# A change to a kernel

A Trainium2 kernel in raw Bass. Each change is traced through the code before it is run; then its result is given, and at the end why.

## The inputs

From the reference program:

~~~python
D_MODEL = 1024
BATCH = 1
SEQ = 512
DEPTH = 1
DEC_BATCH = 8
DEC_SEQ = 4
PAST_LEN = 2048
PAGE_SIZE = 128
LRU_WIDTH = D_MODEL // 2
LRU_BLOCKS = 8
LRU_BLOCK_W = LRU_WIDTH // LRU_BLOCKS
CONV_W = 4
RG_C = 8.0
ATTN_WIDTH = D_MODEL - LRU_WIDTH
HEAD_DIM = 64
N_HEADS = ATTN_WIDTH // HEAD_DIM
IDX_HEADS = 8
IDX_DIM = 64
TOPK_MAX = 256
QBLOCK = 128
D_FF = 4 * D_MODEL
ROPE_THETA = 10000.0
EPS = 1e-6
PROJ_SIZES = (LRU_WIDTH, LRU_WIDTH, ATTN_WIDTH, ATTN_WIDTH, ATTN_WIDTH, IDX_HEADS * IDX_DIM, IDX_DIM, IDX_HEADS)
D_IN_PROJ = sum(PROJ_SIZES)
kernel_name = 'hymba_rglru_dsa_step'
_drawn_inputs = setup_inputs
def setup_inputs(seed: int = 0) -> dict:
    key = jax.random.key(seed)
    ks = jax.random.split(key, 24)
    n_pages = PAST_LEN // PAGE_SIZE
    n_pool = (DEC_BATCH * n_pages * 5) // 4
    nrm = lambda k, shape, s: jax.random.normal(k, shape, jnp.float32) * s
    page_table = jax.random.permutation(ks[0], n_pool)[:DEC_BATCH * n_pages].reshape(DEC_BATCH, n_pages).astype(jnp.int32)
    u = jax.random.uniform(ks[1], (DEPTH, LRU_WIDTH), jnp.float32, 0.9, 0.999)
    a0 = u ** (1.0 / RG_C)
    lam = jnp.log(a0 / (1.0 - a0))
    return {
        'x_prompt': nrm(ks[2], (BATCH, SEQ, D_MODEL), 1.0),
        'x_sample': nrm(ks[3], (DEC_BATCH, DEC_SEQ, D_MODEL), 1.0),
        'cache_k': nrm(ks[4], (DEPTH, n_pool, PAGE_SIZE, N_HEADS, HEAD_DIM), 1.0),
        'cache_v': nrm(ks[5], (DEPTH, n_pool, PAGE_SIZE, N_HEADS, HEAD_DIM), 1.0),
        'cache_kidx': nrm(ks[6], (DEPTH, n_pool, PAGE_SIZE, IDX_DIM), 1.0),
        'state_h': nrm(ks[7], (DEPTH, DEC_BATCH, LRU_WIDTH), 0.5),
        'state_conv': nrm(ks[8], (DEPTH, DEC_BATCH, CONV_W - 1, LRU_WIDTH), 1.0),
        'page_table': page_table,
        'g_pre_mix': 1.0 + nrm(ks[9], (DEPTH, D_MODEL), 0.02),
        'w_in': nrm(ks[10], (DEPTH, D_MODEL, D_IN_PROJ), D_MODEL ** -0.5),
        'conv_w': nrm(ks[11], (DEPTH, CONV_W, LRU_WIDTH), CONV_W ** -0.5),
        'conv_b': nrm(ks[12], (DEPTH, LRU_WIDTH), 0.01),
        'w_a': nrm(ks[13], (DEPTH, LRU_BLOCKS, LRU_BLOCK_W, LRU_BLOCK_W), LRU_BLOCK_W ** -0.5),
        'b_a': nrm(ks[14], (DEPTH, LRU_WIDTH), 0.01),
        'w_i': nrm(ks[15], (DEPTH, LRU_BLOCKS, LRU_BLOCK_W, LRU_BLOCK_W), LRU_BLOCK_W ** -0.5),
        'b_i': nrm(ks[16], (DEPTH, LRU_WIDTH), 0.01),
        'lam': lam,
        'w_out': nrm(ks[17], (DEPTH, D_MODEL, D_MODEL), D_MODEL ** -0.5),
        'g_post_mix': 1.0 + nrm(ks[18], (DEPTH, D_MODEL), 0.02),
        'g_pre_ffn': 1.0 + nrm(ks[19], (DEPTH, D_MODEL), 0.02),
        'w_ff1': nrm(ks[20], (DEPTH, D_MODEL, D_FF), D_MODEL ** -0.5),
        'w_ff2': nrm(ks[21], (DEPTH, D_FF, D_MODEL), D_FF ** -0.5),
        'g_post_ffn': 1.0 + nrm(ks[22], (DEPTH, D_MODEL), 0.02),
    }
def setup_inputs(seed=0):
    import zlib
    import numpy as np
    out = dict(_drawn_inputs(seed))
    spreads = {}
    factors = {'b_a': 22.439, 'b_i': 8.0, 'g_post_mix': 10.704, 'g_pre_ffn': 39.181, 'g_post_ffn': 58.803}
    for name, (base, spread) in spreads.items():
        noise = np.random.default_rng([zlib.crc32(name.encode()), seed]).standard_normal(out[name].shape)
        drawn = base * np.exp(spread * noise) if base else spread * noise
        out[name] = __import__('jax').numpy.asarray(drawn.astype(out[name].dtype))
    for name, factor in factors.items():
        out[name] = (out[name] * factor).astype(out[name].dtype)
    return out
~~~

## The kernel

This version passes the check below. Parts that the changes do not touch are left out, as marked.

~~~python
from contextlib import ExitStack
import concourse.bass as bass
from concourse import mybir
P = 128
F32 = mybir.dt.float32
F32R = mybir.dt.float32r
I32 = mybir.dt.int32
ALU = mybir.AluOpType
ACT = mybir.ActivationFunctionType
AX_X = mybir.AxisListType.X
D_MODEL = 1024
SEQ = 512
# ... lines 13 to 49 left out
PIECE = KT * P
AHEAD = 3
HT = FT // 2
KH = KT // 2
BLOCK = PIECE // 2
LATE = ("S2", "S1", "S3", "S4", "A22")
SUMS = ("S2", "S4")
VALUES = ("T2", "T1", "T3", "T4", "B22")
SECOND = ("M6", "M5", "M7", "M4", "M3")
def done(name, j):
    if name in ("M1", "M2"):
        return 2 * j + (1 if name == "M1" else 2)
    return 2 * HT + 5 * j + SECOND.index(name) + 1
# ... lines 63 to 86 left out
def build(nc, xT_d, par_d, w_in_d, w_value_d, w_kw_d, w_out_d, w_mlp_d, wgate_d, ck_d, cv_d, ci_d, steps_d, pages_d,
          ident_d, rope_d, causal_d, ind_d, newmask_d, keyoff_d, yT_d, kT_d, v_d, kiT_d, lru_d):
    with ExitStack() as ctx:
        def sb(name, shape, dt=F32):
            return ctx.enter_context(nc.sbuf_tensor(name, shape, dt))
        def sem(name):
            return ctx.enter_context(nc.semaphore(name))
# ... lines 94 to 104 left out
        wring = region("wring", [P, 2, 4096])
        arena = region("arena", [P, 17872])
        scp = region("scp", [P, 1152])
# ... lines 108 to 110 left out
        hn_lo = over("hn_lo", [P, KT, NT], "regQ", 0)
        h_rest = over("h_rest", [P, 2 * FT, HALF], "arena", 0)
        value3 = over("value3", [P, 2 * KT, HALF], "regM", 0)
        value4 = over("value4", [P, KT, HALF], "lx", NT)
        raw_at = (("scp", 0), ("wring", 4096), ("wring", 4096 + PIECE), ("wring", 0))
        hi_at = (("qbd", 0), ("wring", 4096 + 2 * PIECE), ("wring", 4096 + 3 * PIECE), ("wring", PIECE))
        w_raw = [over(f"w_raw{s}", [P, PIECE], *raw_at[s], dt=F32) for s in range(4)]
        w_lo = [over(f"w_lo{s}", [P, PIECE], *raw_at[s]) for s in range(4)]
        w_hi = [over(f"w_hi{s}", [P, PIECE], *hi_at[s]) for s in range(4)]
        nh_low = over("nh_low", [P, 4, NT], "regM", 4 * NT)
        nh_high = over("nh_high", [P, 4, NT], "arena", 17864 - 4 * NT)
        nh_lo = over("nh_lo", [P, KT, NT], "regR", 0)
        x_hi = [over(f"x_hi{m}", [P, KT, P], "wring", 4096 + m * PIECE) for m in range(CT)]
        x_lo = [over(f"x_lo{m}", [P, KT, P], "wring", m * PIECE) for m in range(CT)]
        mix_lo = over("mix_lo", [P, KT, NT], "regM", 0)
        mix_low = over("mix_low", [P, CT, NT], "arena", 12960)
        mix_high = [over("mix_high0", [P, CT, HALF], "lx", NT), over("mix_high1", [P, CT, HALF], "arena", 3 * 2048)]
        wo_at = [("qbd", 0)] + [("arena", m * PIECE) for m in range(6)] + [("arena", 17864 - PIECE)]
        wo_hi = [over(f"wo_hi{m}", [P, KT, P], *wo_at[m]) for m in range(KT)]
        def mix_hi(k, hf):
            return mix_low[:, k, hf * HALF:(hf + 1) * HALF] if k < CT else mix_high[hf][:, k - CT, :]
        def wo_lo(m):
            return (x_lo if m < CT else x_hi)[m % CT]
        def nh_hi(k):
            return nh_low[:, k, :] if k < 4 else nh_high[:, k - 4, :]
        smask = over("smask", [P, ROW], "arena", 3 * 2048 + 2 * ROW)
        kwrow = sb("kwrow", [P, 5, 72])
        wgate = region("wgate", [P, 2, CT, P])
        ident = sb("ident", [P, P])
        averager = sb("averager", [P, P])
        causal = sb("causal", [P, P])
        ind = sb("ind", [P, GRP, P])
        ind_r = sb("ind_r", [P, GRP, P], F32R)
        wT = sb("wT", [NS, GRP, P])
        wm = sb("wm", [P, GRP, NS])
        newmask = sb("newmask", [P, NS])
        par = sb("par", [P, NPAR])
        keyoff = sb("keyoff", [P, 1])
# ... lines 149 to 155 stand in the diff
        s3_at = [("wring", 2 * PIECE + BLOCK), ("kw_diag", 0), ("wring", 5 * PIECE + BLOCK)]
        places = {"S2": a11_at, "S4": a12_at, "S3": s3_at, "A22": a22_at, "S1": s1_at}
        b_raw = {b: [over(f"{b}_raw{i}", [P, BLOCK], *at, dt=F32) for i, at in enumerate(ats)] for b, ats in places.items()}
        b_lo = {b: [over(f"{b}_lo{i}", [P, BLOCK], *at) for i, at in enumerate(ats)] for b, ats in places.items()}
        hi_places = {"S2": [("qbd", 0), ("wring", 6 * PIECE + BLOCK)], "S1": [("qbd", BLOCK), ("wring", 0)],
                     "S3": [("wring", 4 * PIECE), ("wring", BLOCK)], "S4": [("wring", 4 * PIECE + BLOCK), ("wring", PIECE)],
# ... lines 162 to 167 stand in the diff
        top = sb("top", [P, TOPK_S])
        least = sb("least", [P, 1])
        counts = sb("counts", [P, 2])
        counts4 = sb("counts4", [NS, CHUNKS, 2])
        room4 = sb("room4", [NS, CHUNKS])
        room = sb("room", [P, 1])
        pack = sb("pack", [P, CT, 36])
        sp = sb("sp", [P, 8 * CT])
        eps = sb("eps", [P, 1])
        root_eps = sb("root_eps", [P, 1])
        steps = sb("steps", [1, KSTEPS * 4], I32)
        stat = sb("stat", [P, 4, 4])
        sstat = sb("sstat", [P, GRP, 8])
        def tiles(region, n=KT):
            return region[:, 0:n * NT].rearrange("p (k t) -> p k t", t=NT)
        xT = tiles(regX)
        hnT = tiles(regR)
        mixT = tiles(regM)
        sqT = tiles(regQ)
        xgT = tiles(regM)
        cos_r, sin_r, rstd_in = (regQ[:, i * NT:(i + 1) * NT] for i in range(4, 7))
        oT = tiles(regR)
        fT = tiles(regM)
        qiT, qT = (regQ[:, i * CT * NT:(i + 1) * CT * NT].rearrange("p (k t) -> p k t", t=NT) for i in range(2))
        S = regX[:, 0:GRP * NKEY].rearrange("p (g c) -> p g c", g=GRP)
        R = regM[:, 0:GRP * NKEY].rearrange("p (g c) -> p g c", g=GRP)
        spare = regM[:, 0:4 * NT]
        lists = spare[0:NS, 0:CHUNKS * TOPK_S].rearrange("q (c i) -> q c i", c=CHUNKS)
        merged = [spare[0:NS, (4 + 2 * i) * TOPK_S:(6 + 2 * i) * TOPK_S] for i in range(2)]
        above, upto = spare[:, 0:ROW], spare[:, ROW:2 * ROW]
        at = 0
        def carve(n):
            nonlocal at
            at += n
            return arena[:, at - n:at]
        kv = carve(3 * 2048).rearrange("p (s b c) -> p s b c", s=3, b=4)
        k_slot = [kv[:, 2], regQ[:, 0:2048].rearrange("p (b c) -> p b c", b=4), kv[:, 0], kv[:, 1]]
        v_slot = [kv[:, 2], kv[:, 0], kv[:, 1], regX[:, 0:2048].rearrange("p (b c) -> p b c", b=4)]
# ... lines 206 to 248 left out
        w_tile = [[wring[:, s, m * PIECE:(m + 1) * PIECE].rearrange("p (k c) -> p k c", k=KT) for m in range(CT)] for s in range(2)]
        w_value = wring[:, 1, :].rearrange("p (k c) -> p k c", k=KT)
# ... lines 251 to 349 left out
        piece_in = [sem(f"piece_in{s}") for s in range(4)]
# ... lines 351 to 358 left out
        prod_mm = sem("prod_mm")
# ... lines 360 to 365 left out
        a11_in = [sem(f"a11_in{i}") for i in range(2)]
        late_in = [sem(f"late_in{i}") for i in range(2)]
        s1_base = [sem(f"s1_base{i}") for i in range(2)]
        s3_base = [sem(f"s3_base{i}") for i in range(2)]
# ... lines 370 to 377 left out
        def a_block(name, j):
            return w_mlp_d[j + (HT if name in ("A21", "A22") else 0)][:, slice(0, BLOCK) if name in ("A11", "A21") else slice(BLOCK, PIECE)]
# ... lines 380 to 388 left out
        block = ctx.enter_context(nc.Block())
        N_CONST = 8
        def load_tiles(eng, block, tiles):
            slot = TILE_SLOT[block]
            src = w_out_d[(block - OUT0) * CT:(block - OUT0 + 1) * CT] if block >= OUT0 else w_in_d[block * CT:(block + 1) * CT]
            for m in tiles:
                eng.dma_start(wring[:, slot, m * PIECE:(m + 1) * PIECE], src[m]).then_inc(w_in[slot][m], 16)
        @block.sync
        def _(eng):
# ... lines 398 to 410 left out
            eng.dma_start(wgate[:, :, :, :], wgate_d).then_inc(const_in, 16)
            load_tiles(eng, Q, range(CT))
            page_regs = [eng.alloc_register(f"page{b4}") for b4 in range(4)]
            def stream(s, slot, landed, table, freed, uses):
                eng.load(page_regs, steps[0:1, bass.ds(s * 4, 4)])
                page = [eng.snap(r, min_val=0, max_val=NPOOL - 1) for r in page_regs]
                if freed is not None:
                    eng.wait_ge(freed, uses)
                for b4 in range(4):
                    eng.dma_start(slot[:, b4, :], table[bass.ds(page[b4], 1), :, :].rearrange("a p c -> p (a c)")).then_inc(landed, 16)
            def keys(s, slot, freed, uses):
                stream(s, k_slot[slot], kv_in[slot], ck_d, freed, uses)
            def values(s, slot, freed, uses):
                stream(s, v_slot[slot], v_in[slot], cv_d, freed, uses)
            def index_keys(j):
                eng.load(page_regs, steps[0:1, j * 4:(j + 1) * 4])
                rows, cols = HD * (j // 8), P * (j % 8)
                for b4 in range(4):
                    page = eng.snap(page_regs[b4], min_val=0, max_val=NPOOL - 1)
                    eng.dma_start(kidxT[0][rows:rows + HD, b4, cols:cols + P],
                                  ci_d[bass.ds(page, 1), :, :].rearrange("a d k -> (a d) k")).then_inc(kidx_in[0], 16)
            eng.wait_ge(steps_in, 16)
            for j in range(NPG):
                index_keys(j)
            keys(0, 0, None, 0)
            eng.wait_ge(qis_rd, 1)
            keys(1, 1, pi_mm, 24)
            keys(2, 2, kd_mm, 5)
            keys(3, 3, kd_mm, 5)
            with eng.Fori(0, KSTEPS // SLOTS - 1) as i:
                for j in range(SLOTS):
                    keys(i * SLOTS + (SLOTS + j), j, k_mm, i * SLOTS + (j + 1))
            values(0, 0, k_mm, KSTEPS - 3)
            values(1, 1, k_mm, KSTEPS - 1)
            values(2, 2, k_mm, KSTEPS)
            values(3, 3, st_tr, 5)
            with eng.Fori(0, KSTEPS // SLOTS - 1) as i:
                for j in range(SLOTS):
                    values(i * SLOTS + (SLOTS + j), j, v_mm, i * SLOTS + (j + 1))
# ... lines 450 to 456 stand in the diff
            eng.wait_ge(gemm_mm, E_WO + 13)
            piece(1, 1)
            piece(2, 2)
            eng.wait_ge(gemm_mm, E_WO + 16)
            piece(3, 3)
            for n in range(4, HT):
# ... lines 463 to 473 stand in the diff
            eng.wait_ge(prod_mm, done("M2", 14))
            load("A22", 1)
# ... lines 476 to 486 stand in the diff
                    load("S1", j + 3)
                    eng.wait_ge(prod_mm, done("M7", j))
                    load("S3", j + 3)
# ... lines 490 to 496 stand in the diff
            eng.wait_ge(prod_mm, done("M3", HT - 1))
            piece(3, FT + 3)
            for i in range(4, 2 * FT):
                eng.wait_ge(piece_mm, i - 3)
                piece(i % 4, FT + i % FT)
            for k in range(KT):
                eng.wait_ge(y_rd, KT + k + 1)
                eng.dma_start(yT_d[:, k, half_cols[1]], xT[:, k, half_cols[1]]).then_inc(stored, 16)
            eng.wait_ge(state_stored, 16 * 4)
            eng.wait_ge(ki_stored, 16)
            eng.wait_ge(first_stored, 16 * KT)
            eng.wait_ge(stored, 16 * KT)
        ci_rows = ci_d.rearrange("n d k -> (n d) k")
        @block.gpsimd
        def _(eng):
            steps = [0]
            def link(ins):
                steps[0] += 1
                ins.then_inc(pool_step, 1)
                eng.wait_ge(pool_step, steps[0])
            def gather(dst, rows, index, landed):
                eng.indirect_dma_start(dst, None, rows, bass.IndirectOffsetOnAxis(ap=index, axis=0)).then_inc(landed, 16)
            nc.gpsimd.memset(pTp_at[:, 0:512], 0.0)
            nc.gpsimd.memset(qbd[:, :, :, :], 0.0)
            nc.gpsimd.memset(xl[:, :, 0:3], 0.0).then_inc(zero_rd, 1)
            nc.gpsimd.memset(scs[0:P - NS, CHUNK:ROW], OUT_OF_REACH).then_inc(pad_rd, 1)
            eng.wait_ge(rows_rd, 1)
            def index_keys(first, last):
                for n in range(first, last):
                    b4, j = n // 8, n % 8
                    gather(kidxT[1][:, b4, j * P:(j + 1) * P], ci_rows, row_i[:, b4, j:j + 1], kidx_in[1])
            eng.wait_ge(xg_even, KT // 2)
            eng.wait_ge(sq_pair, KT // 2)
            index_keys(0, 4)
            def rope(t, out, parts=P):
                r, w = raw[0:parts, t % 2, :], swp[0:parts, t % 2, :]
                eng.wait_ge(gemm_ev, 2 * t + 2)
# ... lines 534 to 557 left out
            for m in range(CT):
                eng.dma_start(wring[:, 0, m * PIECE:(m + 1) * PIECE], w_out_d[m]).then_inc(out_in[m], 16)
# ... lines 560 to 569 left out
            def sum1(n):
                eng.wait_ge(s1_base[n % 2], 16 * (n // 2 + 1))
                eng.dma_start(b_raw["S1"][place("S1", n)][:, :], a_block("A21", n), accum_op=ALU.add).then_inc(s1_in[n % 2], 16)
            def sum3(n):
                eng.wait_ge(neg_rd, n + 1)
                eng.dma_start(b_raw["S3"][place("S3", n)][:, :], a_block("A21", n), accum_op=ALU.add).then_inc(s3_in[n % 2], 16)
# ... lines 576 to 581 left out
        @block.scalar
        def _(eng):
# ... lines 584 to 663 left out
            eng.dma_start(wring[:, 1, :], w_value_d).then_inc(w_value_in, 16)
# ... lines 665 to 675 left out
            def round_weights(block, m):
                eng.wait_ge(w_in[0][m], 16 * TILE_SLOT[:block + 1].count(0))
                if block == XL and m < 3:
                    eng.wait_ge(v_piece, m + 1)
                elif block == XL:
# ... lines 681 to 845 left out
                if u >= 2:
                    transposed_out(u - 2)
                if u in (11, 14, 17, 20):
                    round_recurrent((u - 11) // 3)
                if u == 23:
                    round_output_weights(0)
                if 29 <= u < 33:
                    round_heads(0, u - 29)
            load_tiles(eng, OUT1, range(CT))
            round_output_weights(1)
            round_output_weights(2)
            def sample_heads_out():
                for g in range(GRP):
                    eng.wait_ge(so_tr, g + 1)
                    for m in range(CT):
                        for hh in range(2):
                            h = 2 * m + hh
                            src = bank[6 + g][HD * hh:HD * hh + HD, m * P:(m + 1) * P].rearrange("p (b h t) -> p b h t", b=4, h=NH)[:, :, h, :]
                            dst = mixT[HD * hh:HD * hh + HD, 4 + m, SEQ + 16 * g:SEQ + 16 * g + 16].rearrange("p (b t) -> p b t", b=4)
                            last = nc.scalar.copy(dst, src)
                    last.then_inc(so_ev, 1)
            def mixer_out(hf, i):
                src = gemm_out(E_WO + KT * hf + i)
                m = OUT_ORDER[hf][i]
                c = half_cols[hf]
                nc.scalar.activation(oT[:, m, c], src[:, 0:HALF], ACT.Identity, scale=par[:, G_POST_MIX + m:G_POST_MIX + m + 1])
                nc.scalar.activation(sqT[:, m, c], src[:, 0:HALF], ACT.Square).then_inc(gemm_ev, 1)
            def residual_squares(hf, tiles_):
                for k in tiles_:
                    eng.wait_ge(x1_rd, hf * KT + k + 1)
                    nc.scalar.activation(sqT[:, k, half_cols[hf]], xT[:, k, half_cols[hf]], ACT.Square).then_inc(sq_rd, 1)
            def round_input(hf, tiles_):
                for k in tiles_:
                    eng.wait_ge(hn_f, hf * KT + k + 1)
                    nc.scalar.copy(hn_hi[:, k, half_cols[hf]], hn_f32[hf][:, k, :]).then_inc(hn_hi_rd, 1)
            def round_piece(n):
                eng.wait_ge(piece_in[n % 4], 16 * (n // 4 + 1))
                if n >= 4:
# ... lines 884 to 890 stand in the diff
            for m in range(KT):
                mixer_out(0, m)
                if m == 0:
                    round_output_weights(3)
                    sample_heads_out()
                    round_output_weights(4)
                if m == 1:
                    nc.scalar.activation(root_eps[:, :], eps[:, :], ACT.Sqrt)
                    round_output_weights(5)
                    round_heads(1, 0)
                    round_heads(1, 1)
                if m == 2:
                    round_output_weights(6)
                    round_heads(1, 2)
                    round_heads(1, 3)
                if m == 3:
                    round_output_weights(7)
            root_mean_square("mix0")
            mixer_out(1, 0)
            residual_squares(0, range(0, 4))
            mixer_out(1, 1)
            residual_squares(0, range(4, KT))
            mixer_out(1, 2)
            round_piece(0)
            root_mean_square("x0")
            mixer_out(1, 3)
            mixer_out(1, 4)
            round_input(0, range(0, 4))
            mixer_out(1, 5)
            round_input(0, range(4, KT))
            mixer_out(1, 6)
            round_piece(1)
            mixer_out(1, 7)
            round_piece(2)
            def keep_m1(j):
                eng.wait_ge(prod_mm, done("M1", j))
                nc.scalar.copy(m1[:, j, :], bank[2 * (j % 3)][:, 0:HALF]).then_inc(m1_rd, 1)
            def hidden(r, name, j):
                h = {"C11": h11, "C21": h21, "C22": h22, "C12": h12}[name][:, j, :]
                eng.wait_ge(c_rd, added(name, j))
                nc.scalar.activation(relu_t[:, r % 2, :], h, ACT.Relu).then_inc(mlp_ev, 1)
                eng.wait_ge(mlp_ev, r + 1)
                nc.scalar.activation(h, relu_t[:, r % 2, :], ACT.Square).then_inc(h_rd, 1)
            def late_hidden(name, j):
                hidden(HT + 3 * j + ("C21", "C22", "C12").index(name), name, j)
            def negate(n):
                eng.wait_ge(s3_base[n % 2], 16 * (n // 2 + 1))
                a = b_raw["S3"][place("S3", n)][:, :]
                nc.scalar.activation(a, a, ACT.Identity, scale=-1.0).then_inc(neg_rd, 1)
            def round_values(name, first, last):
                for k in range(first, last):
                    if name == "B22":
                        eng.wait_ge(hn_f, 2 * KT)
                    else:
                        eng.wait_ge(t_rd, 4 * k + ("T1", "T2", "T3", "T4").index(name) + 1)
                    nc.scalar.copy(value_hi(name, k), value_f32(name, k)).then_inc(hn_hi_rd, 1)
# ... lines 947 to 952 stand in the diff
                    eng.wait_ge(prod_mm, done({"S2": "M6", "S3": "M7", "S1": "M5", "A22": "M4", "S4": "M3"}[name], n - 2))
                elif n == 1:
                    eng.wait_ge(prod_mm, done("M2", 13 if name == "S2" else 15))
                else:
                    eng.wait_ge(prod_mm, done("M2", 12 if name in ("S2", "S1") else 13))
                nc.scalar.copy(b_hi[name][n % 2][:, :], b_raw[name][place(name, n)][:, :]).then_inc(w_hi_rd, 1)
            def round_hidden(half, k):
                nc.scalar.copy(h_hi(k), h_all[:, hidden_tile_at(half, k), :]).then_inc(h_hi_rd, 1)
            def output(half, m):
                c = half_cols[half]
                eng.wait_ge(piece_mm, half * FT + 4 * m + 4)
                src = bank[m % 4]
                nc.scalar.activation(sqO[:, m, :], src[:, 0:HALF], ACT.Square)
                nc.scalar.activation(fT[:, m, c], src[:, 0:HALF], ACT.Identity, scale=par[:, G_POST_FFN + m:G_POST_FFN + m + 1]).then_inc(mlp_ev, 1)
            eng.wait_ge(state_stored, 16 * 4)
            for j in range(HT):
                if j in (3, 4):
                    residual_squares(1, range(3 * j - 9, 3 * j - 6))
                if j == 5:
                    residual_squares(1, range(6, KT))
                keep_m1(j)
                if j + AHEAD < HT:
                    round_piece(j + AHEAD)
                if j == 0:
                    root_mean_square("mix1")
                if j == 7:
                    root_mean_square("x1")
                if j == 8:
                    negate(0)
                if 10 <= j < 14:
                    round_values("T2", j - 10, j - 9)
                    round_values("T1", j - 10, j - 9)
                if j == 12:
                    negate(1)
                if j == 14:
                    round_block("S2", 0)
                    round_block("S1", 0)
                    round_values("T3", 0, 2)
                if j == 15:
                    round_block("S3", 0)
                    round_values("T3", 2, KH)
                    round_block("S4", 0)
                if j >= 2:
                    hidden(j - 2, "C11", j - 2)
            round_values("T4", 0, KH)
            hidden(HT - 2, "C11", HT - 2)
            round_values("B22", 0, KH)
            hidden(HT - 1, "C11", HT - 1)
# ... lines 1001 to 1024 stand in the diff
            eng.wait_ge(prod_mm, done("M5", HT - 1))
            eng.wait_ge(h_rd, HT + 3 * (HT - 1) + 1)
            for k in range(HT, HT + KT):
                round_hidden(0, k)
            late_hidden("C22", HT - 1)
            round_last_piece(2)
            for k in range(HT + KT, FT):
                round_hidden(0, k)
            late_hidden("C12", HT - 1)
            eng.wait_ge(h_rd, HIDDEN)
            for half in range(2):
                for i in range(FT):
                    n = half * FT + i
                    if half == 1 and i == 3:
                        root_mean_square("mlp0")
                    if i % 4 == 3:
                        output(half, i // 4)
                    if n + AHEAD < 2 * FT:
                        round_last_piece(n + AHEAD)
                    if half == 0 and i >= FT - 4:
                        p = i - FT + 4
                        eng.wait_ge(piece_mm, n + 1)
                        for k in range(p * KT, (p + 1) * KT):
                            round_hidden(1, k)
            root_mean_square("mlp1")
        @block.vector
        def _(eng):
            steps = [0]
            vec = nc.vector
            def link(ins):
                steps[0] += 1
                ins.then_inc(dve_step, 1)
                eng.wait_ge(dve_step, steps[0])
            vec.memset(eps[:, :], EPS)
            vec.memset(averager[:, :], 1.0 / D_MODEL).then_inc(averager_rd, 1)
            eng.wait_ge(par_in, 16)
            for k in range(1, KT, 2):
# ... lines 1062 to 1119 left out
            for u in range(24):
                n, h = u // NH + 1, u % NH
                nk = P * (n + 1)
                acc = scp[:, SCP_AT[n]:SCP_AT[n] + nk]
# ... lines 1124 to 1131 left out
            for n in range(1, QB):
                last = scp[:, SCP_AT[n] + n * P:SCP_AT[n] + (n + 1) * P]
                link(vec.tensor_tensor(last, last, causal[:, :], ALU.add))
            link(vec.tensor_copy(work_p, scp[:, :]))
# ... lines 1136 to 1143 left out
            link(vec.tensor_tensor(work_p, work_p, scp[:, :], ALU.not_equal))
            vec.tensor_scalar(scp[:, :], work_p, -OUT_OF_REACH, OUT_OF_REACH, ALU.mult, ALU.add).then_inc(pmask_rd, 1)
# ... lines 1146 to 1303 left out
            def masked(u):
                n, h = u // NH, u % NH
                nk = P * (n + 1)
                mask = causal[:, :] if n == 0 else scp[:, SCP_AT[n]:SCP_AT[n] + nk]
# ... lines 1308 to 1339 left out
                    pair_out((u - 6) // 2)
                if u in (13, 16, 19, 22):
                    rest_of_recurrent((u - 13) // 3)
                if u == 25:
                    rest_of_output_weights(0)
                if 32 <= u < 36:
                    rest_of_heads(0, u - 32)
            sample_out(1)
            for m in range(1, KT):
                rest_of_output_weights(m)
                if m >= CT:
                    rest_of_heads(1, m - CT)
            eng.wait_ge(x_again, 16)
            def rest_of_piece(n):
                eng.wait_ge(w_hi_rd, n + 1)
                vec.tensor_tensor(w_lo[n % 4][:, :], w_raw[n % 4][:, :], w_hi[n % 4][:, :].bitcast(F32), ALU.subtract).then_inc(w_lo_rd, 1)
            def rest_of_input(hf, k):
                c = half_cols[hf]
                eng.wait_ge(hn_hi_rd, hf * KT + k + 1)
                vec.tensor_tensor(hn_lo[:, k, c], hn_f32[hf][:, k, :], hn_hi[:, k, c].bitcast(F32), ALU.subtract).then_inc(hn_lo_rd, 1)
            def values(k):
                b11, b21 = (hn_f32[0][:, i + k, :] for i in (0, KH))
                b12, b22 = (hn_f32[1][:, i + k, :] for i in (0, KH))
                eng.wait_ge(hn_f, KT + 2 * k + 2)
                vec.tensor_tensor(b11, b12, b11, ALU.subtract).then_inc(t_rd, 1)
                eng.wait_ge(t_rd, 4 * k + 1)
                vec.tensor_tensor(t2[:, k, :], b22, b11, ALU.subtract).then_inc(t_rd, 1)
                vec.tensor_tensor(b12, b12, b22, ALU.subtract).then_inc(t_rd, 1)
                eng.wait_ge(t_rd, 4 * k + 2)
                vec.tensor_tensor(b21, b21, t2[:, k, :], ALU.subtract).then_inc(t_rd, 1)
            def rest_of_values(name, first=0, last=KH):
                for k in range(first, last):
                    eng.wait_ge(hn_hi_rd, split_value(name, k))
                    vec.tensor_tensor(value_lo(name, k), value_f32(name, k), value_hi(name, k).bitcast(F32), ALU.subtract).then_inc(hn_lo_rd, 1)
            def weights(name, n):
                return b_raw[name][place(name, n)][:, :]
            def s2(n):
                eng.wait_ge(a11_in[n % 2], 16 * (n // 2 + 1))
# ... lines 1378 to 1384 stand in the diff
                eng.wait_ge(w_hi_rd, split_block(name, n))
                vec.tensor_tensor(b_lo[name][place(name, n)][:, :], weights(name, n), b_hi[name][n % 2][:, :].bitcast(F32),
                                  ALU.subtract).then_inc(w_lo_rd, 1)
            def add(name, j):
                bank_of, dst, src = {"C11": ("M2", h11, m1), "U1": ("M6", h12, m1), "U2": ("M7", h22, h12), "T": ("M5", h12, h12),
                                     "C21": ("M4", h21, h22), "C22": ("M5", h22, h22), "C12": ("M3", h12, h12)}[name]
                eng.wait_ge(prod_mm, done(bank_of, j))
                if name == "C11":
                    eng.wait_ge(m1_rd, j + 1)
                else:
                    before = {"U1": ("C11", HT - 1), "U2": ("U1", j), "T": ("U1", j), "C21": ("U2", j), "C22": ("U2", j), "C12": ("T", j)}[name]
                    eng.wait_ge(c_rd, added(*before))
                b = bank[2 * (j % 3) + 1 if name == "C11" else late_bank(bank_of, j)]
                vec.tensor_tensor(dst[:, j, :], b[:, 0:HALF], src[:, j, :], ALU.add).then_inc(c_rd, 1)
            def sum_of_squares(hf, landed, counts, first=1, last=KT, order=OUT_ORDER[0]):
                c, total = half_cols[hf], order[0]
                for k in range(first, last):
                    eng.wait_ge(landed, counts + k + 1)
                    ins = vec.tensor_tensor(sqT[:, total, c], sqT[:, total, c], sqT[:, order[k], c], ALU.add)
                    if k < KT - 1:
                        link(ins)
                if last == KT:
                    ins.then_inc(sum_rd, 1)
            def sum_of_output(half, k):
                eng.wait_ge(mlp_ev, HIDDEN + half * KT + k + 1)
                ins = vec.tensor_tensor(sqO[:, 0, :], sqO[:, 0, :], sqO[:, k, :], ALU.add)
                if k < KT - 1:
                    link(ins)
                else:
                    ins.then_inc(sum_rd, 1)
            def mark(ins):
                steps[0] += 1
                ins.then_inc(dve_step, 1)
                return steps[0]
            def residuals_and_squares(hf):
                c = half_cols[hf]
                total = sqT[:, 0, c]
                for k in range(KT + 3):
# ... lines 1423 to 1460 left out
            def rest_of_last_piece(i):
                eng.wait_ge(w_hi_rd, SPLIT + i + 1)
                vec.tensor_tensor(w_lo[i % 4][:, :], w_raw[i % 4][:, :], w_hi[i % 4][:, :].bitcast(F32), ALU.subtract).then_inc(w_lo_rd, 1)
# ... lines 1464 to 1482 left out
            for j in range(HT):
# ... lines 1484 to 1499 left out
                    s2(0)
                    s4(0)
                if j == 7:
                    inverse_rms("x1")
                if 7 <= j < 11:
                    normalized_input(1, j - 7)
                    normalized_input(1, KH + j - 7)
                    values(j - 7)
                if j + AHEAD < HT:
                    rest_of_piece(j + AHEAD)
                if 9 <= j < 13:
                    rest_of_values("T2", j - 9, j - 8)
                    rest_of_values("T1", j - 9, j - 8)
                if j == 13:
                    rest_of_block("S2", 0)
                    rest_of_block("S1", 0)
                    rest_of_values("T3", 0, 2)
                if j == 14:
                    rest_of_block("S3", 0)
                    rest_of_values("T3", 2, KH)
                    rest_of_block("S4", 0)
                if j == 15:
                    rest_of_values("T4")
            add("C11", HT - 1)
            for j in range(HT):
                n = j + 1
                if j >= 1:
                    add("C21", j - 1)
                    add("C22", j - 1)
                if n < HT:
                    s2(n)
                if j >= 1:
                    add("C12", j - 1)
                else:
                    rest_of_values("B22")
                if n < HT:
                    s4(n)
                rest_of_block("A22", j)
# ... lines 1538 to 1551 stand in the diff
            add("C22", HT - 1)
            for k in range(HT, HT + KT):
                rest_of_hidden(0, k)
            add("C12", HT - 1)
            rest_of_last_piece(2)
            for k in range(HT + KT, FT):
                rest_of_hidden(0, k)
            for half in range(2):
                for i in range(FT):
                    n = half * FT + i
                    if half == 1:
                        if i == 5:
                            inverse_rms("mlp0")
                        if 6 <= i < 14:
                            final(0, i - 6)
                    if i % 4 == 3 and i > 3:
                        sum_of_output(half, i // 4)
                    if n + AHEAD < 2 * FT:
                        rest_of_last_piece(n + AHEAD)
                    if half == 0 and i >= FT - 4:
                        p = i - FT + 4
                        for k in range(p * KT, (p + 1) * KT):
                            rest_of_hidden(1, k)
            inverse_rms("mlp1")
            last_results()
        @block.tensor
        def _(eng):
            pe = nc.tensor
            def mean_square(norm, squares, k, first=0):
                for b, c in zip(NORMS[NORM[norm]][1], half_cols):
                    if b is not None:
                        ins = pe.matmul(bank[b][:, 0:HALF], averager[:, :], squares[:, k, c], start=(k == first), stop=(k == KT - 1))
                if k == KT - 1:
                    ins.then_inc(ssq_mm, 1)
            def slot_free(e):
                if e >= 4:
                    eng.wait_ge(gemm_ev, e - 3)
            def product(e, hf, lhs, rhs, parts=P, ready=None, middle=None):
# ... lines 1590 to 1601 left out
            def weights(block, m):
                slot = TILE_SLOT[block]
                if block == OUT0:
                    eng.wait_ge(out_in[m], 16)
                    return w_tile[slot][m]
                eng.wait_ge(w_in[slot][m], 16 * TILE_SLOT[:block + 1].count(slot))
# ... lines 1608 to 1641 left out
            for u in range(0, 24, 2):
# ... lines 1643 to 1646 left out
                elif u == 2:
# ... lines 1648 to 1681 left out
            def key_scores(s):
# ... lines 1683 to 1686 left out
                elif s == 0:
# ... lines 1688 to 1694 left out
            def lru_gate(c, u):
# ... lines 1696 to 1703 left out
                pe.matmul(bank[6 + n % 2][:, 0:HALF], wgate[:, u // 2, c, :], xcs[c % 2][:, hf * HALF:(hf + 1) * HALF],
                          start=True, stop=True).then_inc(lg_mm, 1)
            def half_product(block, e, hf, m, middle=None):
                w = weights(block, m)
# ... lines 1708 to 1716 left out
            def value_tile(i):
                j, e = V_ORDER[i], E_V + i
                slot_free(e)
                for k in range(KT):
# ... lines 1721 to 1726 left out
                    if j < 4 and k % 2 == 1:
                        if k == KT - 1:
                            ins.then_inc(gemm_mm, 1)
                        elif i == 4:
# ... lines 1731 to 1747 left out
            def sample_mask(n):
# ... lines 1749 to 1753 left out
                elif n >= 2:
# ... lines 1755 to 1758 left out
            def sample_transposes(n):
# ... lines 1760 to 1764 left out
                elif n == 5:
                    eng.wait_ge(sm_ev, 10)
                elif n > 5:
                    eng.wait_ge(st_ev, n)
                elif n >= 2:
# ... lines 1770 to 1807 left out
            def split_half(block, first_e, m, hf, middle=None):
                p, e = (block - XL) * CT + m, first_e + 2 * m + hf
# ... lines 1810 to 1887 left out
            def att_transposes(u):
# ... lines 1889 to 1892 left out
                elif u == 0:
# ... lines 1894 to 1909 left out
            for u in range(ATT_UNITS + 5):
# ... lines 1911 to 1918 left out
                elif u % 3 == 1 and MID_VALUES + 1 + u // 3 < KSTEPS:
# ... lines 1920 to 1941 left out
            def mixer_product(e, hf, m, opening):
# ... lines 1943 to 1945 left out
                for k in range(KT):
                    if opening and (hf, k) == (0, 0):
                        eng.wait_ge(mix_lo_rd, CT)
                    elif opening and k >= CT:
# ... lines 1950 to 1973 left out
            def product(b, lhs_hi, lhs_lo, rhs_hi, rhs_lo, ready=None):
# ... lines 1975 to 1980 left out
                ins.then_inc(prod_mm, 1)
            def first_product(second, j):
                s, c = j % 4, half_cols[0]
                cols = slice(BLOCK * second, BLOCK * second + BLOCK)
# ... lines 1985 to 1993 left out
            def late_product(name, j):
                block, value = {"M6": ("S2", "T2"), "M5": ("S1", "T1"), "M7": ("S3", "T3"), "M4": ("A22", "T4"), "M3": ("S4", "B22")}[name]
                eng.wait_ge(w_lo_rd, split_block(block, j))
# ... lines 1997 to 2004 left out
                product(late_bank(name, j), b_hi[block][j % 2][:, :], b_lo[block][place(block, j)][:, :], lambda k: value_hi(value, k),
# ... lines 2006 to 2022 left out
            for j in range(HT):
                late_product("M6", j)
                late_product("M5", j)
# ... lines 2026 to 2039 left out
def kernel(x_prompt, x_sample, cache_k, cache_v, cache_kidx, state_h, state_conv, page_table, g_pre_mix, w_in, conv_w,
# ... lines 2041 to 2063 left out
    w2 = a["w2"][0].reshape(4, KT, P, KT, P).transpose(3, 0, 2, 1, 4).reshape(FT, P, PIECE)
    w_mlp = np.concatenate([w1, w2], axis=0)
    w_kw = wi[:, 3072:3144].reshape(KT, P, 72).transpose(1, 0, 2)
    wgate = np.zeros((P, 2, CT, P), f4)
    for n, w in enumerate((a["w_a"][0], a["w_i"][0])):
        for j in range(8):
            o = HD * (j % 2)
            wgate[o:o + HD, n, j // 2, o:o + HD] = w[j]
# ... lines 2072 to 2088 left out
    arrays = {
        "xT": xT, "par": par, "w_in": w_in_tiles, "w_value": blocks(part["v"], 512)[0], "w_kw": w_kw, "w_out": blocks(a["w_out"][0], P),
        "w_mlp": w_mlp, "wgate": wgate,
# ... lines 2092 to 2113 left out
~~~

## The check

Each version is built for the chip and then run in the instruction-level simulator with its race detector on. The run must end, and the outputs must be finite and agree with the reference within bounds. A version can fail by a data race, a semaphore race, a deadlock, NaN or inf, wrong values, a read of memory that it has not written, or a refusal by the build. The simulator fills memory that was never written with NaN and refuses most reads of bytes that still belong to an earlier tile.

## Change 1, to the kernel above

~~~diff
--- before.py
+++ after.py
@@ -149,7 +149,7 @@
         pages = sb("pages", [P, 4, NPG // 2], I32)
         row_i = sb("row_i", [P, 4, NPG // 2], I32)
         kw_diag = region("kw_diag", [P, KT * 72])
-        a11_at = [("wring", 3 * PIECE), ("scp", 0)]
+        a11_at = [("wring", 3 * PIECE), ("scp", 0), ("wgate", BLOCK)]
         a12_at = [("wgate", 0), ("scp", BLOCK), ("wring", 7 * PIECE)]
         a22_at = [("wring", 3 * PIECE + BLOCK), ("wring", 7 * PIECE + BLOCK)]
         s1_at = [("wring", 2 * PIECE), ("wgate", BLOCK), ("wring", 5 * PIECE)]
@@ -162,6 +162,8 @@
                      "A22": [("wring", 6 * PIECE), ("wring", PIECE + BLOCK)]}
         b_hi = {b: [over(f"{b}_hi{i}", [P, BLOCK], *at) for i, at in enumerate(ats)] for b, ats in hi_places.items()}
         def place(name, n):
+            if name == "S2":
+                return 2 if n == HT - 1 else n % 2
             return n % len(places[name])
         wkw = kw_diag[:, :].rearrange("p (k c) -> p k c", k=KT)
         m8 = sb("m8", [P, 3, 8])
@@ -450,7 +452,7 @@
             def piece(s, n):
                 eng.dma_start(w_raw[s][:, :], w_mlp_d[n]).then_inc(piece_in[s], 16)
             def load(name, n):
-                block, landed = {"S2": ("A11", a11_in), "S4": ("A12", late_in), "A22": ("A22", late_in), "S1": ("A22", s1_base), "S3": ("A11", s3_base)}[name]
+                block, landed = {"S2": ("A11", a11_in), "S4": ("A12", late_in), "A22": ("A22", piece_in), "S1": ("A22", s1_base), "S3": ("A11", s3_base)}[name]
                 eng.dma_start(b_raw[name][place(name, n)][:, :], a_block(block, n)).then_inc(landed[n % 2], 16)
             eng.wait_ge(pa_m, ATT_UNITS)
             piece(0, 0)
@@ -463,11 +465,12 @@
                 eng.wait_ge(prod_mm, done("M2", n - 4))
                 piece(n % 4, n)
                 if n == 4:
-                    for name in ("S1", "S3", "S2", "S4", "A22"):
+                    for name in ("S1", "S3", "S2", "S4"):
                         load(name, 0)
                 if n == 6:
                     load("S1", 1)
                     load("S3", 1)
+            load("A22", 0)
             eng.wait_ge(prod_mm, done("M2", 12))
             load("S2", 1)
             load("S4", 1)
@@ -476,11 +479,13 @@
             eng.wait_ge(w_sum_rd, summed("S2", 0))
             load("S1", 2)
             load("S3", 2)
-            for j in range(HT):
+            for j in range(HT - 2):
                 eng.wait_ge(prod_mm, done("M6", j))
                 if j + 2 < HT:
+                    load("S4", j + 2)
+                    if j + 2 == HT - 1:
+                        eng.wait_ge(prod_mm, done("M5", j))
                     load("S2", j + 2)
-                    load("S4", j + 2)
                 if j + 3 < HT:
                     eng.wait_ge(w_sum_rd, summed("S2", j + 1))
                     eng.wait_ge(prod_mm, done("M5", j))
@@ -490,7 +495,9 @@
                 if j + 2 < HT:
                     eng.wait_ge(prod_mm, done("M4", j))
                     load("A22", j + 2)
+            eng.wait_ge(prod_mm, done("M5", HT - 2))
             piece(0, FT)
+            eng.wait_ge(prod_mm, done("M6", HT - 1))
             piece(1, FT + 1)
             eng.wait_ge(prod_mm, done("M4", HT - 1))
             piece(2, FT + 2)
@@ -884,7 +891,7 @@
                     eng.wait_ge(prod_mm, done("M2", n - 4))
                 nc.scalar.copy(w_hi[n % 4][:, :], w_raw[n % 4][:, :]).then_inc(w_hi_rd, 1)
             def round_last_piece(i):
-                eng.wait_ge(piece_in[i % 4], 16 * (4 + i // 4 + 1))
+                eng.wait_ge(piece_in[i % 4], 16 * ((HT // 4 if i % 4 >= 2 else HT // 4 + HT // 2) + i // 4 + 1))
                 if i >= 4:
                     eng.wait_ge(piece_mm, i - 3)
                 nc.scalar.copy(w_hi[i % 4][:, :], w_raw[i % 4][:, :]).then_inc(w_hi_rd, 1)
@@ -947,6 +954,8 @@
             def round_block(name, n):
                 if name == "S3":
                     eng.wait_ge(s3_in[n % 2], 16 * (n // 2 + 1))
+                elif name == "A22":
+                    eng.wait_ge(piece_in[n % 2], 16 * (HT // 4 + n // 2 + 1))
                 else:
                     eng.wait_ge(w_sum_rd, summed("S2" if name in ("S1", "S2") else "S4", n))
                 if n >= 2:
@@ -1001,24 +1010,25 @@
             for j in range(HT):
                 n = j + 1
                 round_block("A22", j)
+                if n == HT:
+                    round_last_piece(0)
                 if j >= 1:
                     late_hidden("C21", j - 1)
                 if n < HT:
                     round_block("S2", n)
+                    round_block("S1", n)
                 if j + 2 < HT:
                     negate(j + 2)
                 if j >= 1:
                     late_hidden("C22", j - 1)
                 if n < HT:
-                    round_block("S1", n)
+                    round_block("S3", n)
+                else:
+                    round_last_piece(1)
                 if j >= 1:
                     late_hidden("C12", j - 1)
                 if n < HT:
-                    round_block("S3", n)
                     round_block("S4", n)
-                else:
-                    round_last_piece(0)
-                    round_last_piece(1)
                 eng.wait_ge(h_rd, j + 1)
                 round_hidden(0, j)
             late_hidden("C21", HT - 1)
@@ -1378,7 +1388,7 @@
                 eng.wait_ge(s1_in[n % 2], 16 * (n // 2 + 1))
                 vec.tensor_tensor(weights("S2", n), weights("S1", n), weights("S2", n), ALU.subtract).then_inc(w_sum_rd, 1)
             def s4(n):
-                eng.wait_ge(late_in[n % 2], 32 * (n // 2 + 1))
+                eng.wait_ge(late_in[n % 2], 16 * (n // 2 + 1))
                 eng.wait_ge(w_sum_rd, summed("S2", n))
                 vec.tensor_tensor(weights("S4", n), weights("S4", n), weights("S2", n), ALU.subtract).then_inc(w_sum_rd, 1)
             def rest_of_block(name, n):
@@ -1538,14 +1548,15 @@
                 if n < HT:
                     rest_of_block("S2", n)
                     rest_of_block("S1", n)
-                    rest_of_block("S3", n)
+                else:
+                    rest_of_last_piece(0)
                 add("U1", j)
                 if n < HT:
+                    rest_of_block("S3", n)
                     rest_of_block("S4", n)
                 add("U2", j)
                 add("T", j)
                 if n == HT:
-                    rest_of_last_piece(0)
                     rest_of_last_piece(1)
                 rest_of_hidden(0, j)
             add("C21", HT - 1)
~~~

### Trace

1. The diff, in order.
 - `a11_at` gains a third place, ("wgate", BLOCK); `place("S2", n)` returns 2 only for n = HT-1.
 - `load` moves A22's semaphore from `late_in` to `piece_in`, indexed n % 2.
 - `load("A22", 0)` moves from the n == 4 group to just after the piece loop.
 - The sync loop now runs to HT-2. It loads S4 before S2, and the last S2 also waits for M5(j).
 - `piece(0, FT)` waits for M5(HT-2); `piece(1, FT+1)` waits for M6(HT-1).
 - `round_last_piece` and `round_block("A22")` get new `piece_in` counts. The scalar order of S1, S3 and last pieces changes.
 - `s4` waits 16 per use instead of 32. Vector's `rest_of_block("S3")` and `rest_of_last_piece(0)` move.

2. Constants. P = 128 and D_MODEL = 1024 give KT = 8, PIECE = 1024, BLOCK = 512, FT = 32, HT = 16. `wgate` holds 2*4*128 = 1024 columns, so columns 512 to 1023 fit the third S2 place exactly. `wring` has 8192 columns.

3. Third S2 place. S1 place 1 is the same bytes and holds S1(1), S1(4), ..., S1(13); S1(15) is at place 0. Does S2(15) overwrite S1(13) too early? At j = 13 sync waits for `done("M5", 13)`, and M5(13) is the PE product reading S1(13)'s low part. Its split and `s2(13)` precede that product. S1(16) does not exist. Closed by the `j + 2 == HT - 1` wait.

4. S4 and S2 order. S4(j+2) at place (j+2) % 3 replaces S4(j-1); the wait for M6(j) follows M3(j-1) in PE order. S2(j+2) for j < 13 replaces S2(j), freed by M6(j). Both hold.

5. Bytes of the early last pieces. `w_raw0` is scp 0 to 1023, which held S2(13) and S4(13). S2(15) is now in wgate and S4(15) is at place 0. M5(14) comes after M3(13), so scp is free. `w_hi0` is qbd 0 to 1023, holding the high parts of S2(14) and S1(14), read by M6(14) and M5(14); that wait covers both. `w_raw1` is wring 4096 to 5119, the high parts of S3(14) and S4(14), and M6(15) follows M3(14). `w_hi1` is 6144 to 7167: A22(14)'s high part, and S2(15)'s, read by M6(15). The memory is free in every case.

6. Split counters. Scalar still rounds A22(j), S2(n), S1(n), S3(n), S4(n), with pieces 0 and 1 after A22(15). Vector produces low parts in the same order. So `split_block` counts keep their meaning.

7. Waiting cycles. Scalar at j = 15 waits for piece 0 (after M5(14)) and later piece 1 (after M6(15)). M6(15) needs S2(15)'s low part, issued by Vector at j = 14. Vector at j = 15 reaches `rest_of_last_piece(0)` before `add("U1", 15)`, needing only scalar's first piece. The bank-reuse waits of `late_product` are left out; the printed lines show no cycle.

8. Counts on `piece_in`. Pieces 0 to 15 give each semaphore four uses, 64. A22 adds eight uses to each of `piece_in[0]` and `piece_in[1]`. A22(0) expects 16*(4+0+1) = 80, A22(14) expects 16*(4+7+1) = 192, last piece 0 expects 16*(4+8+0+1) = 208, and last piece 2 expects 80. The totals are consistent. `s4(0)` waits for 16 on `late_in[0]`, now fed by S4 alone: S4(0) gives 16 and S4(2) gives 32. Right as well.

9. Can two DMAs be in flight on one `piece_in` while something waits for the first? Originally `piece(n % 4, n)` waited for `done("M2", n - 4)`, so the previous user had landed and been consumed. Now take A22(0):
 - piece 12 is issued after M2(8), raising `piece_in[0]` from 48 to 64;
 - pieces 13, 14 and 15 follow, the last after M2(11);
 - `load("A22", 0)` follows at once, with no wait of its own, also incrementing `piece_in[0]`;
 - the wait for M2(12) stands after it.
 Scalar's `round_piece(12)` waits for `piece_in[0] >= 16 * (12 // 4 + 1)` = 64.

10. Does M2(11) imply that piece 12 landed? M2(11) uses piece 11, rounded by scalar at j = 8. The banks of M1(11) and M2(11) are those of j = 8, emptied by `keep_m1(8)` and C11(8). Scalar rounds piece 12 at j = 9, after `keep_m1(9)`. Vector splits it at j = 9 as well. The full bodies of `first_product` and Vector's early loop are left out, but no printed line makes M2(11) need piece 12. Both DMAs may therefore be outstanding.

11. Does the common sync queue order them? The Trainium skill, "DMA: Bandwidth & Descriptors", says completion is not FIFO per issuing engine, that a DMA's 16 increments come from engines finishing independently, and that two in-flight DMAs on one semaphore can let the earlier wait pass before its data lands. So `>= 64` can be met by increments of A22(0), and `nc.scalar.copy(w_hi[0]...)` can read piece 12 early. The suspicion holds.

12. Remaining uses. A22(1) is issued after M2(14), so piece 13 has landed: safe. A22(j+2) waits for M4(j), which read A22(j): safe. `piece(0, FT)` waits for M5(14), but M5 precedes M4 within a trip ("M6", "M5", "M7", "M4", "M3"), and A22(14) was issued after M4(12). Nothing printed proves A22(14) landed, so its wait for 192 can be met by piece 0's increments. `piece(1, FT+1)` after M6(15) has the same gap against A22(15) on `piece_in[1]`. These two repeat the fault of step 9.

13. Weighing. The memory places, totals and split order hold up. The `piece_in` semaphores, however, receive increments from unordered DMAs while scalar waits for the first one: A22(0) against piece 12, then last piece 0 against A22(14), then last piece 1 against A22(15). The missing order exists in the program whatever the timing, and the wait for 64 is met first. The data race behind it depends on that same ambiguous wait. The forecast is a semaphore race, reported at `piece_in[0]`.

Verdict before the run: it fails with a semaphore race (chance of passing: 12 in 100).

### Result

The version failed with a semaphore race.

~~~text
SemaphoreRace: SP (I-1229) increments semaphore 219:piece_in0 from 64 to 80 and is not ordered after Activation (I-2769)'s wait for it >= 64, which can be met by SP (I-1222) (incremented it to 64) and also by this update: on hardware the wait may pass after either.
~~~

## Trying a fix

Step 9 found it: SP's I-1229, 64 to 80 on `piece_in0`, is `load("A22", 0)`; I-1222 is piece 12, awaited by Activation's I-2769. Step 12's pairs likewise need order: A22(14) and A22(15) must be consumed before last pieces 0 and 1.

~~~diff
--- before.py
+++ after.py
@@ -471,6 +471,6 @@
                     load("S1", 1)
                     load("S3", 1)
+            eng.wait_ge(prod_mm, done("M2", 12))
             load("A22", 0)
-            eng.wait_ge(prod_mm, done("M2", 12))
             load("S2", 1)
             load("S4", 1)
@@ -496,9 +496,8 @@
                     eng.wait_ge(prod_mm, done("M4", j))
                     load("A22", j + 2)
-            eng.wait_ge(prod_mm, done("M5", HT - 2))
+            eng.wait_ge(prod_mm, done("M4", HT - 2))
             piece(0, FT)
-            eng.wait_ge(prod_mm, done("M6", HT - 1))
+            eng.wait_ge(prod_mm, done("M4", HT - 1))
             piece(1, FT + 1)
-            eng.wait_ge(prod_mm, done("M4", HT - 1))
             piece(2, FT + 2)
             eng.wait_ge(prod_mm, done("M3", HT - 1))
~~~

M2(12), M4(14) and M4(15) consume piece 12, A22(14) and A22(15), so each next increment follows the wait it could have met. Counts and places stay. The later waits could close a cycle, but M4(15) needs A22(15), rounded before Activation waits for last piece 1, and Vector splits it before either last piece. Bank waits in left-out lines remain the chief doubt, with any fault that the first one hid. Chance of passing: 85 in 100.

The patched version passed the check.

The run confirms that waits on M2(12), M4(14) and M4(15) suffice in the simulator and close no cycle; the patched version was not run on a chip. The patch cures the fault. It gives up some overlap: last piece 1 now follows M4(15), where the change and the kernel before it asked only for M6(15). Last piece 0 still does not wait for M6(15). The try's "must be consumed" is stricter than the rule: it would also be enough that each last piece is ordered after the increments of the A22 load before it. The two last-piece waits were not tested alone.

## Why change 1 failed

The message reports an increment that is not ordered after a wait that it could meet. Such an increment is also safe when it is ordered after the increments that the wait counts; A22(0) is ordered after neither. Before the change the pieces had `piece_in` to themselves, and A22 shared `late_in` with S4, where `s4` waited for 32 per use and so for both loads together. The Trainium skill ("DMA: Bandwidth & Descriptors") gives the harm: a DMA's engines finish independently, so A22(0)'s early increments can fill the count and the copy can read stale parts of piece 12. A chip would be exposed too (not run).

The trace in hindsight. The forecast was right. Steps 9 to 11 decided it: two loads on `piece_in[0]`, the wait for 64, and completion that is not FIFO per issuing engine. Step 7 leaned on left-out bank waits, and step 10 on the unseen body of `first_product`. The message settles the doubt of step 10 by naming the pair as unordered. Step 12's further pairs, last piece 0 against A22(14) and last piece 1 against A22(15), were not reported and not run by themselves. In the patched version those last pieces follow M4(14) and M4(15), the products that read these A22 blocks. The patched version also bears out the places, counts and split order kept from steps 3, 4, 6 and 8, in the simulator. Step 5 argued from the waits for M5(14) and M6(15), which the patch moves later, so the run does not test that the memory is free that early.

To carry over. When a change moves a DMA onto a semaphore that another DMA stream already uses, check that each new increment is ordered after the wait that it could meet, or after the increments that this wait counts, or that the wait counts both loads together. Matching totals and one issuing queue do not give that order.
